# A change to a kernel

A Trainium2 kernel in raw Bass. Each change is traced through the code before it is run; then its result is given, and at the end why.

## The inputs

From the reference program:

~~~python
D_MODEL = 1024
BATCH = 1
SEQ = 128
DEPTH = 2
DEC_BATCH = 1
DEC_SEQ = 256
PAST_LEN = 128
GRID_W = 64
N_MIXERS = 2
N_HGRN_LAYERS = (DEPTH + 1) // 2
N_ATTN_LAYERS = DEPTH // 2
HGRN_HEADS = D_MODEL // 128
HGRN_DK = D_MODEL // HGRN_HEADS
HGRN_DV = D_MODEL // HGRN_HEADS
HGRN_CHUNK = 32
DIFF_HEADS = 8
DIFF_QK_DIM = D_MODEL // (2 * DIFF_HEADS)
DIFF_V_DIM = D_MODEL // DIFF_HEADS
ROPE_THETA = 10000.0
Q_BLOCK = 128
MOE_GROUPS = 4
MOE_EXPERTS_PER_GROUP = 4
MOE_N_EXPERTS = MOE_GROUPS * MOE_EXPERTS_PER_GROUP
MOE_TOP_K = 2
MOE_D_FF = D_MODEL // 2
EPS = 1e-6
kernel_name = "hybrid_hgrn2_diffattn_hmoe_diffusion_step"
~~~

The reference program's inputs, by name, type and shape:

~~~text
x_prompt: float32 [1, 128, 1024]
x_sample: float32 [1, 256, 1024]
c: float32 [1, 1024]
cache_k: float32 [1, 1, 128, 8, 2, 64]
cache_v: float32 [1, 1, 128, 8, 128]
state_hgrn: float32 [1, 1, 2, 8, 128, 128]
c_ctx: float32 [1024]
norm_g: float32 [2, 2, 1024]
w_ada: float32 [2, 1024, 6144]
b_ada: float32 [2, 6144]
hgrn_w_in: float32 [1, 1024, 5120]
hgrn_lb_logits: float32 [1, 2, 1024]
hgrn_onorm_g: float32 [1, 128]
hgrn_w_out: float32 [1, 1024, 1024]
attn_w_qkv: float32 [1, 1024, 3072]
attn_qn_g: float32 [1, 64]
attn_kn_g: float32 [1, 64]
attn_lambda: float32 [1, 4, 64]
attn_subln_g: float32 [1, 128]
attn_w_out: float32 [1, 1024, 1024]
moe_w_group: float32 [2, 1024, 4]
moe_b_group: float32 [2, 4]
moe_w_expert: float32 [2, 1024, 16]
moe_b_expert: float32 [2, 16]
moe_w_gate: float32 [2, 16, 1024, 512]
moe_w_up: float32 [2, 16, 1024, 512]
moe_w_down: float32 [2, 16, 512, 1024]
~~~

## The kernel

This version passes the check below. Parts that the changes do not touch are left out, as marked.

~~~python
from contextlib import ExitStack
import numpy as np
import concourse.bass as bass
from concourse import mybir
ALU = mybir.AluOpType
ACT = mybir.ActivationFunctionType
F32 = mybir.dt.float32
I32 = mybir.dt.int32
U8 = mybir.dt.uint8
X_AXIS = mybir.AxisListType.X
P = 128
D = 1024
KC = D // P
T = 3
TOK = T * P
HEADS = 8
LEVELS = 7
PAIRED = 5
EXPERTS = 16
GROUPS = 4
SLOTS = 64
PAIRS = EXPERTS // 2
DFF = 512
EPS = 1e-6
DQK = 64
GRID_W = 64
# ... lines 27 to 35 stand in the diff
    for name, n in (("ident", P), ("tri", P), ("iota", P), ("ones", P),
                    ("rope", 2 * 2 * DQK), ("over", 5), ("first", 4), ("base", EXPERTS), ("pad", 1)):
        CONST[name] = (at, at + n)
        at += n
    return at
N_CONST = const_layout()
def shape_constants():
# ... lines 43 to 47 left out
    put("ident", np.eye(P))
    put("tri", i[:, None] < i[None, :])
    put("iota", np.tile(i % SLOTS, (P, 1)))
    put("ones", np.ones((P, P)))
    half = DQK // 2
# ... lines 53 to 62 left out
    put("over", np.tile(np.arange(1, 6) * SLOTS, (P, 1)))
    put("first", np.tile([4, 3, 2, 1], (P, 1)))
    put("base", np.tile(np.arange(EXPERTS) * SLOTS, (P, 1)))
# ... lines 66 to 76 left out
class Chain:
    def __init__(self, eng, sem):
        self.eng, self.sem, self.n, self.turn = eng, sem, 0, 0
    def __call__(self, ins):
        self.n += 1
        ins.then_inc(self.sem, 1)
        self.eng.wait_ge(self.sem, self.turn + self.n)
def trunk(nc, a, out):
    with ExitStack() as ctx:
        def sb(name, shape, dt=F32, within=ctx):
            return within.enter_context(nc.sbuf_tensor(name, shape, dt))
        def sem(name):
            return ctx.enter_context(nc.semaphore(name))
        ring = [sb(f"ring{s}", [P, 4096]) for s in range(RING)]
        x = sb("x", [P, T, D])
        xn = sb("xn", [P, T, D])
        uT = sb("uT", [P, KC, TOK])
        gates = sb("gates", [P, 2, D])
# ... lines 95 to 111 left out
        lam = sb("lam", [P, 8])
        ssq = sb("ssq", [P, T * HEADS])
        bank = [ctx.enter_context(nc.psum_tensor(f"bank{b}", [P, 512], F32)) for b in range(8)]
        def const(name):
            return con[:, CONST[name][0]:CONST[name][1]]
        ident, tri, iota, ones = const("ident"), const("tri"), const("iota"), const("ones")
# ... lines 118 to 121 left out
            return ring[slot][:, :].rearrange("p (k f n) -> p k f n", k=KC, f=4)
        def down_rows(slot):
            return ring[slot][:, :].rearrange("p (g j n) -> p g j n", g=2, j=2)
        full = [[sem(f"full{n}_{s}") for s in range(RING)] for n in range(2)]
        used = [[sem(f"used{n}_{s}") for s in range(RING)] for n in range(2)]
# ... lines 127 to 133 stand in the diff
            mean_ready=("mean", 0, 3), o_mean=("mean", 1, 3), mean2=("mean", 2, 3),
            root=("root", 0, 3), o_root=("root", 1, 3), root2=("root", 2, 3),
            xn_ready=("xn_ready", 0, 6), xn2_ready=("xn_ready", 3, 6),
            xT_done=("xT_done", 0, 24), oT_done=("xT_done", 8, 24), xT2_done=("xT_done", 16, 24),
            uT_act=("uT_act", 0, 12), oT_act=("uT_act", 4, 12), uT2_act=("uT_act", 8, 12),
# ... lines 139 to 141 left out
            gate_mm=("gate_mm", 0, 8), gate_ready=("gate_ready", 0, 8), out_mm=("out_mm", 0, 6),
            x_updated=("x_updated", 0, 6), logit_mm=("logit_mm", 0, 1), logit_biased=("logit_biased", 0, 1),
            logit_T=("logit_T", 0, 1), group_centred=("group_centred", 0, 1), group_exp=("group_exp", 0, 1),
            expert_centred=("expert_centred", 0, 1), expert_exp=("expert_exp", 0, 1), selected=("selected", 0, 1),
            rank_mm=("rank_mm", 0, 1), h_T=("h_T", 0, 6), h_act=("h_act", 0, 3), h_dve=("h_dve", 0, 3))
# ... lines 147 to 154 stand in the diff
        def need(eng, n, name, count):
            _, before, each = signals[name]
            eng.wait_ge(S[n][name], count + before + n * each)
        hg = {k: sem(f"hg_{k}") for k in (
            "states_in", "qzz", "q_ready", "zf_ready", "zb_ready", "v_ready",
# ... lines 160 to 167 stand in the diff
        uses_before = [[5, 5, 2, 2, 5, 5], [3, 3, 3, 3, 4, 4]]
        full_before = [[80, 80, 32, 32, 272, 272], [48, 48, 48, 48, 64, 64]]
        def hgrn_memory(stack):
            def t(name, shape, dt=F32):
                return sb("hg_" + name, shape, dt, stack)
            return dict(raw=t("raw", [P, 2, 512]), s0=t("s0", [P, 2 * HEADS, P]), sout=t("sout", [P, 2 * HEADS, P]),
                        q=t("q", [P, 2, TOK]), ff=t("ff", [P, 2, TOK]), kf=t("kf", [P, 2, TOK]),
                        fb=t("fb", [P, 2, TOK]), kb=t("kb", [P, 2, TOK]), kd=t("kd", [P, TOK]),
                        qaf=t("qaf", [P, TOK]), qab=t("qab", [P, TOK]), tf=t("tf", [P, TOK]), tb=t("tb", [P, TOK]),
                        att=t("att", [P, TOK]), v=t("v", [P, 2, T, P]), kbT=t("kbT", [P, 4, P]),
                        s1=t("s1", [P, 2, P]), sg=t("sg", [P, 2, 512]))
        def attn_memory(stack):
            def t(name, shape, dt=F32):
                return sb("at_" + name, shape, dt, stack)
            return dict(raw=t("raw", [P, 2, 512]), qT=t("qT", [P, HEADS, T, P]), kT=t("kT", [P, HEADS, 4, P]),
                        v=t("v", [P, T + 1, D]))
        def moe_memory(stack):
            def t(name, shape, dt=F32):
                return sb("moe_" + name, shape, dt, stack)
            return dict(h=t("h", [P, T, D]), own=t("own", [P, T, D]), lT=t("lT", [20, TOK]), lg=t("lg", [P, T, 20]),
                        r=t("r", [P, T, EXPERTS + 2]), sel=t("sel", [P, T, EXPERTS]),
                        sel2=t("sel2", [P, 2, T, EXPERTS]), place=t("place", [P, 2, T, EXPERTS]),
# ... lines 190 to 195 stand in the diff
                        sg=t("sg", [P, 2, 256]), hh=t("hh", [P, 2, 256]), hT=t("hT", [P, 2, 2, P]),
                        oe=t("oe", [P, 2, 512]))
        mem = {}
        for key, make in (("hgrn", hgrn_memory), ("attn", attn_memory), ("moe0", moe_memory)):
# ... lines 200 to 206 stand in the diff
        AT["ck"] = xn[:, 2, :]
        at_tmp = uT[:, :, :].rearrange("p k t -> p (k t)")
        AT["rt"] = AT["raw"][:, 0, :]
        AT["probs"] = at_tmp[:, 0:1536].rearrange("p (b c n) -> p b c n", b=2, c=2)
        AT["a"] = at_tmp[:, 1536:2304].rearrange("p (b n) -> p b n", b=2)
        AT["aT"] = at_tmp[:, 2304:3072].rearrange("p (b n) -> p b n", b=2)
# ... lines 213 to 220 left out
        def expert_passes(eng, n, before, body, after=None):
            def whole(p, base):
                before(p)
                body(0, base, True, False)
                with eng.Fori(1, PAIRS - 1) as i:
                    body(i, base + i, False, False)
                body(PAIRS - 1, base + (PAIRS - 1), False, True)
                if after is not None:
                    after(p)
            whole(0, 0)
            count = passes(eng, n)
            with eng.If(count > 1):
                with eng.Fori(1, count) as p:
                    whole(p, p * PAIRS)
            return count
        block = ctx.enter_context(nc.Block())
        @block.sync
        def _(sp):
# ... lines 239 to 253 left out
            def experts(n):
                def body(i, it, first, last):
                    for slot, (name, e) in enumerate((("moe_w_gate", 0), ("moe_w_up", 0), ("moe_w_gate", 1),
                                                      ("moe_w_up", 1), ("moe_w_down", 0), ("moe_w_down", 1))):
                        sp.wait_ge(used[n][slot], it + uses_before[n][slot])
# ... lines 259 to 287 left out
            for b in range(4):
                sp.wait_ge(used[0][b], count * PAIRS + uses_before[0][b])
                ada(1, b, b, 0)
            for b in range(2):
                sp.wait_ge(used[0][4 + b], count * PAIRS + uses_before[0][4 + b])
# ... lines 293 to 301 left out
            sp.wait_ge(S[1]["added"], count * T)
# ... lines 303 to 306 left out
        def _(pe):
            mm = nc.tensor.matmul
# ... lines 309 to 332 left out
            def gate(n, raw, which):
                for q in range(4):
                    need(pe, n, "diag", 4 * which + q + 1)
                    mm(bank[q][:, :], ones, raw[:, q % 2, :], start=True, stop=True).then_inc(S[n]["gate_mm"], 1)
# ... lines 337 to 364 left out
            def experts(n):
# ... lines 366 to 396 left out
                def full_slot(slot, it):
                    pe.wait_ge(full[n][slot], it * 16 + (full_before[n][slot] + 16))
                def gather(half, it):
                    if half == 0:
                        pe.wait_ge(s["onehot"], it + 1)
                    for k in range(4):
                        for t in range(T):
                            last = mm(bank[half][:, k * P:(k + 1) * P],
# ... lines 405 to 407 left out
                def gate_up(e, part, it):
                    slot = 2 * e + part
                    full_slot(slot, it)
                    for k in range(KC):
                        for g in range(2):
                            last = mm(bank[2 + e][64 * g:64 * g + 64, 256 * part:256 * part + 256],
                                      m["xe"][:, k, 64 * e:64 * e + 64],
                                      cols(slot)[:, k, 256 * g:256 * g + 256],
                                      start=(k == 0), stop=(k == KC - 1))
                    last.then_inc(used[n][slot], 1)
                def down(it):
                    full_slot(4, it)
                    full_slot(5, it)
                    pe.wait_ge(s["oe_ready"], it * 2)
                    for half in range(2):
                        for g in range(2):
                            for j in range(2):
                                for e in range(2):
                                    last = mm(bank[5 + 2 * half][64 * e:64 * e + 64, :],
# ... lines 427 to 429 left out
                                    if half == 1 and g == 1 and j == 1:
                                        last.then_inc(used[n][4 + e], 1)
                        if half == 0:
                            last.then_inc(s["oe_mm"], 1)
# ... lines 434 to 442 stand in the diff
                    for e in range(2):
                        for j in range(2):
                            turned = nc.tensor.transpose(
                                bank[4][:, 256 * e + j * P:256 * e + (j + 1) * P],
                                m["hh"][:, e, :].rearrange("p (c two) -> p two c", two=2)[:, j, :], ident)
                    turned.then_inc(s["hT_done"], 1)
                    if not last:
# ... lines 450 to 460 stand in the diff
            pe.wait_ge(c_ready, 1)
            raw = HG["raw"]
            modulation(0, raw, [(b, b, 0) for b in range(4)])
            to_features(0, xn, "xn_ready", T, "x")
            def proj(h, b, turn, part):
                w = head_cols(4 + b)
                if part == 0:
                    pe.wait_ge(full[0][4 + b], turn * 64 + 64)
                if part < 6:
                    f = (0, 2, 3)[part // 2]
                    to = bank[part // 2]
                    if part % 2 == 0:
                        pe.wait_ge((hg["q_ready"], hg["zf_ready"], hg["zb_ready"])[part // 2], h)
                    for k in range(4 * (part % 2), 4 * (part % 2) + 4):
                        last = mm(to[:, 0:TOK], w[:, k, f, :], uT[:, k, :], start=(k == 0), stop=(k == KC - 1))
                    if part % 2 == 1:
                        last.then_inc(hg["qzz"], 1)
                else:
                    if part == 6:
                        pe.wait_ge(hg["v_ready"], h)
                    tiles, ks = {6: ((0, 1), range(KC)), 7: ((2,), range(4)), 8: ((2,), range(4, KC))}[part]
                    for t in tiles:
                        for k in ks:
                            last = mm(bank[3][:, t * P:(t + 1) * P], uT[:, k, t * P:(t + 1) * P], w[:, k, 1, :],
                                      start=(k == 0), stop=(k == KC - 1))
                    if part == 8:
                        last.then_inc(used[0][4 + b], 1)
            def tiles3(to, lhs, rhs):
                for t in range(T):
                    last = mm(to[:, t * P:(t + 1) * P], lhs[:, t * P:(t + 1) * P], rhs[:, t * P:(t + 1) * P],
                              start=True, stop=True)
                return last
            def blocks3(to, lhs, rhs, size):
                for t in range(T):
                    for g in range(P // size):
                        here = slice(t * P + g * size, t * P + (g + 1) * size)
# ... lines 497 to 506 left out
            def scan(h, b, turn, following, before):
# ... lines 508 to 543 left out
                pe.wait_ge(hg["v_ready"], h + 1)
# ... lines 545 to 548 left out
                pe.wait_ge(hg["o_out"], h)
# ... lines 550 to 553 left out
                for t, (sf, sbk) in ((1, (HG["s0"][:, h, :], HG["s1"][:, 1, :])),
                                     (2, (HG["s1"][:, 0, :], HG["s0"][:, h + HEADS, :]))):
                    to, here = bank[7][:, t * P:(t + 1) * P], slice(t * P, (t + 1) * P)
# ... lines 557 to 603 left out
            def turn_heads(m):
                pe.wait_ge(at["normed"], m + 1)
                if m >= 2:
                    pe.wait_ge(at["qkT"], m - 1)
# ... lines 608 to 610 left out
                last.then_inc(at["turned"], 1)
            for m, slot in enumerate((4, 5, 0, 1, 2, 3)):
                pe.wait_ge(full[1][slot], 16 if slot >= 4 else 32)
                for t in range(T):
                    b = 3 * m + t
                    if b >= 2:
                        if b - 2 < 12:
                            pe.wait_ge(at["normed"], b - 1)
                        else:
                            pe.wait_ge(at["v_ready"], b - 2 - 12 + 1)
# ... lines 621 to 623 left out
                    last.then_inc(at["proj"], 1)
# ... lines 625 to 627 left out
            pe.wait_ge(at["v_ready"], 6)
            pe.wait_ge(at["qkT"], 12)
            modulation(1, raw, [(4 + b, slot, turn) for b, (slot, turn) in enumerate(
                ((4, 1), (5, 1), (0, 2), (1, 2), (2, 2), (3, 2), (4, 2), (5, 2)))])
            pe.wait_ge(at["cache_in"], 32)
# ... lines 633 to 645 left out
            def scores(u):
                h, t = units[u]
                lo, hi = key_tiles(t)
                if u >= 3:
                    pe.wait_ge(at["probs"], u - 2)
# ... lines 651 to 653 left out
                last.then_inc(at["scores"], 1)
            def turn_probs(u):
                h, t = units[u]
                lo, hi = key_tiles(t)
                pe.wait_ge(at["diff"], u + 1)
# ... lines 659 to 661 left out
                last.then_inc(at["aT"], 1)
            def attend(u):
                h, t = units[u]
                lo, hi = key_tiles(t)
                pe.wait_ge(at["aT_ready"], u + 1)
                if u >= 1:
                    pe.wait_ge(at["o_out"], u)
# ... lines 669 to 671 left out
                last.then_inc(at["av"], 1)
# ... lines 673 to 689 left out
        def _(act):
            A = nc.scalar.activation
            def squares(n, name):
                for t in range(T):
                    A(xn[:, t, :], x[:, t, :], ACT.Square, accum_out=stat[:, 0, t:t + 1]).then_inc(S[n][name], 1)
            def root(n, ready, name, count=T, row=1):
                need(act, n, ready, 1)
                A(stat[:, 2, 0:count], stat[:, row, 0:count], ACT.Sqrt).then_inc(S[n][name], 1)
            def modulate(n, done, name, banks=(0, 1, 2, 3)):
                for k in range(0, KC, 2):
                    need(act, n, done, k + 1)
                    for c, lo, hi in COND:
                        last = A(uT[:, k, lo * P:hi * P], bank[banks[k % 4]][:, lo * P:hi * P], ACT.Identity,
                                 bias=mod[:, 0, k, c:c + 1], scale=mod[:, 1, k, c:c + 1])
                    last.then_inc(S[n][name], 1)
            def raw_out(n, raw, b, to, slot, uses, turned):
                act.wait_ge(used[n][slot], uses)
                if turned is not None:
                    need(act, n, "mod_T", turned)
                A(raw[:, b, :], bank[to][:, :], ACT.Copy).then_inc(S[n]["mod_raw"], 1)
            def gate_out(n, base, banks=(0, 1, 2, 3)):
                for c in range(2):
                    for half in range(2):
                        q = 2 * c + half
                        need(act, n, "gate_mm", base + q + 1)
                        A(gates[:, c, 512 * half:512 * half + 512], bank[banks[q]][:, :], ACT.Copy)\
                            .then_inc(S[n]["gate_ready"], 1)
            def turned_out(n):
                for k in range(0, KC, 2):
                    need(act, n, "oT_done", k + 1)
                    A(uT[:, k, :], bank[k % 4][:, 0:TOK], ACT.Identity, scale=head_gain[:, n:n + 1])\
                        .then_inc(S[n]["oT_act"], 1)
            def experts(n):
                s, m = S[n], MOE
                squares(n, "squares2")
                root(n, "mean2", "root2")
                modulate(n, "xT2_done", "uT2_act")
                for q in range(0, 6, 2):
                    need(act, n, "h_T", q + 1)
                    A(permuted(q // 2, 0), bank[q % 4][:, :].rearrange("p (j q k) -> p j q k", j=4, k=KC), ACT.Copy)\
                        .then_inc(s["h_act"], 1)
                need(act, n, "group_centred", 1)
                A(m["t4"][:, 1, :, :], m["t4"][:, 0, :, :], ACT.Exp).then_inc(s["group_exp"], 1)
                need(act, n, "expert_centred", 1)
                A(m["t4"][:, 6, :, :], m["t4"][:, 5, :, :], ACT.Exp).then_inc(s["expert_exp"], 1)
# ... lines 735 to 744 stand in the diff
                        rows(it + 1)
                    act.wait_ge(s["hT_done"], it + 1)
                    A(m["hT"][:, :, :, :].rearrange("p e j n -> p (e j n)"), bank[4][:, :], ACT.Copy)\
# ... lines 748 to 769 stand in the diff
            act.dma_start(small_rows[0:32, :], a["norm_g"].rearrange("l n (k p) -> (l n k) p", p=P)).then_inc(small_in, 16)
            act.dma_start(bias_rows[:, :], a["b_ada"].rearrange("l (k p) -> (l k) p", p=P)).then_inc(small_in, 16)
            act.wait_ge(c_in, 32)
            A(c_sig[:, :, :], c_raw[:, :, :], ACT.Sigmoid).then_inc(c_sigmoid, 1)
            act.wait_ge(x_in, 32)
            squares(0, "squares")
            root(0, "mean_ready", "root")
# ... lines 777 to 780 left out
            def head_out(h, b, heads_done):
# ... lines 782 to 784 left out
                A(HG["q"][:, b, :], bank[0][:, 0:TOK], ACT.Copy).then_inc(hg["q_ready"], 1)
                act.wait_ge(hg["qzz"], h * 3 + 2)
                A(HG["ff"][:, b, :], bank[1][:, 0:TOK], ACT.Sigmoid)
                A(HG["kf"][:, b, :], bank[1][:, 0:TOK], ACT.Sigmoid, scale=-1.0).then_inc(hg["zf_ready"], 1)
                act.wait_ge(hg["qzz"], h * 3 + 3)
                A(HG["fb"][:, b, :], bank[2][:, 0:TOK], ACT.Sigmoid)
                A(HG["kb"][:, b, :], bank[2][:, 0:TOK], ACT.Sigmoid, scale=-1.0).then_inc(hg["zb_ready"], 1)
            def rest_out(h, b, turn):
                act.wait_ge(hg["kbT"], h + 1)
                A(HG["kbT"][:, :, :], bank[6][:, :], ACT.Copy).then_inc(hg["kbT_ready"], 1)
# ... lines 795 to 807 left out
            for m in range(6):
                act.wait_ge(hg["g_mm"], m + 1)
                if m >= 2:
                    act.wait_ge(hg["gated"], m - 1)
                A(HG["sg"][:, m % 2, :], bank[4 + m % 2][:, :], ACT.Silu).then_inc(hg["silu_g"], 1)
# ... lines 813 to 820 left out
            act.dma_start(AT["v"][:, T, :], a["cache_v"][0, 0].rearrange("p h d -> p (h d)")).then_inc(at["cache_in"], 16)
# ... lines 822 to 828 left out
            act.dma_start(AT["ck"], a["cache_k"][0, 0].rearrange("p h c d -> p (h c d)")).then_inc(at["cache_in"], 16)
            for b in range(18):
                act.wait_ge(at["proj"], b + 1)
                if b < 12:
                    if b >= 2:
                        act.wait_ge(at["turned"], b - 1)
                    A(AT["sq"][:, b % 2, :], bank[b % 2][:, :], ACT.Square).then_inc(at["squares"], 1)
                    act.wait_ge(at["meansq"], b + 1)
                    A(stat[:, 2, 0:8], stat[:, 1, 0:8], ACT.Sqrt).then_inc(at["root"], 1)
                else:
                    half, t = divmod(b - 12, T)
                    A(AT["v"][:, t, 512 * half:512 * half + 512], bank[b % 2][:, :], ACT.Copy).then_inc(at["v_ready"], 1)
                if 1 <= b <= 12:
                    m = b - 1
                    part, rest = divmod(m, 6)
                    half, t = divmod(rest, T)
                    act.wait_ge(at["turned"], m + 1)
                    dst = AT["qT"] if part == 0 else AT["kT"]
                    A(dst[:, 4 * half:4 * half + 4, t, :], bank[6 + m % 2][:, :].rearrange("p (j n) -> p j n", j=4),
                      ACT.Copy).then_inc(at["qkT"], 1)
            act.wait_ge(at["v_ready"], 6)
# ... lines 850 to 854 left out
            for half in range(2):
                act.wait_ge(at["ckT"], half + 1)
                A(AT["kT"][:, 4 * half:4 * half + 4, T, :], bank[6 + half][:, :].rearrange("p (j n) -> p j n", j=4),
                  ACT.Copy).then_inc(at["ckT_ready"], 1)
            gate_out(1, 0)
            act.wait_ge(at["lam_sum"], 1)
            A(lam[:, 2:4], lam[:, 0:2], ACT.Exp).then_inc(at["lam_exp"], 1)
            units = [(h, t) for h in range(HEADS) for t in range(T)]
            def turned_probs(u):
                n = P if units[u][1] == 0 else 3 * P
                act.wait_ge(at["aT"], u + 1)
                if u >= 2:
                    act.wait_ge(at["av"], u - 1)
                A(AT["aT"][:, u % 2, 0:n], bank[6][:, 0:n], ACT.Copy).then_inc(at["aT_ready"], 1)
            def head_squares(u):
                h, t = units[u]
                act.wait_ge(at["o_out"], u + 1)
                if u >= 8:
                    act.wait_ge(at["ssq"], u - 7)
                A(AT["raw"][:, u // 4 % 2, P * (u % 4):P * (u % 4 + 1)], xn[:, t, h * P:(h + 1) * P], ACT.Square,
                  accum_out=ssq[:, 8 * t + h:8 * t + h + 1]).then_inc(at["ssq"], 1)
            for u, (h, t) in enumerate(units):
                n = P if t == 0 else 3 * P
                act.wait_ge(at["negmax"], u + 1)
                if u >= 2:
                    act.wait_ge(at["diff"], u - 1)
# ... lines 881 to 884 left out
                last.then_inc(at["probs"], 1)
# ... lines 886 to 899 left out
        def _(dve):
# ... lines 901 to 912 left out
            def block_columns(n, blk, to, count):
# ... lines 914 to 917 left out
                v.tensor_tensor(adaln[:, blk, :, :], adaln[:, blk, :, :], bias, ALU.add).then_inc(S[n]["mod_cols"], 1)
# ... lines 919 to 948 left out
            def update_x(n, tmp):
                for m in range(6):
                    half, t = divmod(m, T)
                    c = 0 if t == 0 else 1
                    here = slice(512 * half, 512 * half + 512)
# ... lines 954 to 957 left out
                    v.tensor_tensor(x[:, t, here], x[:, t, here], tmp[:, m % 2, :], ALU.add).then_inc(S[n]["x_updated"], 1)
            def head_mean(n, sums):
                v.tensor_scalar(stat[:, 1, 0:24], sums, 1.0 / P, EPS, ALU.mult, ALU.add).then_inc(S[n]["o_mean"], 1)
# ... lines 961 to 976 left out
            def experts(n):
# ... lines 978 to 983 left out
                v.tensor_scalar(m["lT"][:, :], bank[4][0:20, 0:TOK], br[:, n:n + 1], None, ALU.add).then_inc(s["logit_biased"], 1)
# ... lines 985 to 1024 left out
                own(v.tensor_scalar(m["r"][:, :, 0:16], m["r"][:, :, 0:16], NOT_HERE, None, ALU.add))
                own(v.tensor_reduce(m["nf"][:, 0:1], bank[6][:, 48:64], X_AXIS, ALU.max))
                own(v.tensor_scalar(m["nf"][:, 1:6], const("over"), m["nf"][:, 0:1], None, ALU.is_lt))
                own(v.tensor_reduce(m["nf"][:, 6:7], m["nf"][:, 1:6], X_AXIS, ALU.add))
                own(v.tensor_scalar(m["nf"][:, 7:8], m["nf"][:, 6:7], 1.0, None, ALU.add))
                v.tensor_copy(m["npass"][:, :], m["nf"][:, 7:8]).then_inc(s["passes_ready"], 1)
                def onehots(pair):
                    for t in range(T):
                        rr = m["r"][:, t, bass.ds(pair * 2, 2)]
                        last = v.tensor_tensor(m["g"][:, t, :, :], iota[:, 0:SLOTS].unsqueeze(1).broadcast_to([P, 2, SLOTS]),
                                               rr.unsqueeze(2).broadcast_to([P, 2, SLOTS]), ALU.is_equal)
                    last.then_inc(s["onehot"], 1)
                def places():
                    need(dve, n, "group_exp", 1)
                    need(dve, n, "expert_exp", 1)
                    own(v.tensor_reduce(t1[:, 4, :], t4[:, 1, :, :], X_AXIS, ALU.add))
                    own(v.tensor_tensor(t4[:, 10, :, :], t4[:, 6, :, :], t4[:, 11, :, :], ALU.mult))
                    own(v.tensor_reduce(t1[:, 5, :], t4[:, 10, :, :], X_AXIS, ALU.add))
# ... lines 1043 to 1045 left out
                    for j, onehot in ((0, 7), (1, 9)):
                        for t in range(T):
                            own(v.tensor_tensor(m["sel2"][:, j, t, :].rearrange("p (g j) -> p g j", g=4),
                                                t4[:, 2, t, :].unsqueeze(2).broadcast_to([P, 4, 4]),
                                                t4[:, onehot, t, :].unsqueeze(1).broadcast_to([P, 4, 4]), ALU.mult))
                    for j in range(2):
                        own(v.tensor_tensor(m["place"][:, j, :, :], m["sel2"][:, j, :, :], m["r"][:, :, 0:16], ALU.mult))
                    own(v.tensor_reduce(m["rank"][:, :, :], m["place"][:, :, :, :], X_AXIS, ALU.add))
                    base = const("base").unsqueeze(1).broadcast_to([P, T, EXPERTS])
                    for j in range(2):
                        own(v.tensor_tensor(m["place"][:, j, :, :], m["sel2"][:, j, :, :], base, ALU.mult))
                    own(v.tensor_reduce(m["first_row"][:, :, :], m["place"][:, :, :, :], X_AXIS, ALU.add))
# ... lines 1058 to 1063 stand in the diff
                        turn[0] += 1
                        ins.then_inc(s["placed"], 1)
                        dve.wait_ge(s["placed"], p * PLACED + turn[0])
                    flat = {k: m[k][:, :, :].rearrange("p j t -> p (j t)")
                            for k in ("rank", "first_row", "pw", "here", "below", "rowf", "row", "hw")}
                    if not isinstance(p, int):
                        v.tensor_scalar(flat["rank"], flat["rank"], float(SLOTS), None, ALU.subtract)\
                            .then_inc(s["shifted"], 1)
                        dve.wait_ge(s["shifted"], p * 2)
                    then(v.tensor_scalar(flat["here"], flat["rank"], 0.0, None, ALU.is_ge))
                    then(v.tensor_scalar(flat["below"], flat["rank"], float(SLOTS), None, ALU.is_lt))
                    then(v.tensor_tensor(flat["here"], flat["here"], flat["below"], ALU.mult))
                    then(v.tensor_tensor(flat["hw"], flat["pw"], flat["here"], ALU.mult))
                    then(v.tensor_tensor(flat["rowf"], flat["rank"], flat["first_row"], ALU.add))
                    then(v.tensor_tensor(flat["rowf"], flat["rowf"], flat["here"], ALU.mult))
                    then(v.tensor_copy(flat["row"], flat["rowf"]))
                def rows(it):
                    dve.wait_ge(s["gathered"], it * 2 + 2)
                    v.tensor_copy(m["xe"][:, 4:8, :], bank[1][:, :].rearrange("p (k n) -> p k n", k=4)).then_inc(s["xe_dve"], 1)
                at_pass = [0]
                def before(p):
                    if not isinstance(p, int):
                        v.tensor_scalar(m["r"][:, :, 0:16], m["r"][:, :, 0:16], float(SLOTS), None, ALU.subtract)\
                            .then_inc(s["shifted"], 1)
                        dve.wait_ge(s["shifted"], p * 2 - 1)
                    at_pass[0] = p
                    onehots(0)
                    rows(p * PAIRS)
                def body(i, it, first, last):
                    if not last:
                        onehots(i + 1)
                    if first:
# ... lines 1096 to 1101 stand in the diff
                        v.tensor_tensor(m["hh"][:, e, :], m["sg"][:, e, :], bank[2 + e][:, 256:512], ALU.mult)\
                            .then_inc(s["h_ready"], 1)
                    if not last:
                        rows(it + 1)
# ... lines 1106 to 1119 stand in the diff
            v.tensor_tensor(cT[:, :, 0:2].rearrange("p k c -> p c k"), c_raw[:, :, :], c_sig[:, :, :], ALU.mult)\
                .then_inc(c_ready, 1)
            own(v.memset(HG["att"][:, :], 0.0))
            dve.wait_ge(small_T, 1)
            own(v.tensor_copy(small[:, :], bank[4][:, 0:32]))
            own(v.tensor_copy(bias_col[:, :], bank[4][:, 32:128]))
            mean(0, "squares", "mean_ready")
            normalise(0, "root", "xn_ready")
# ... lines 1128 to 1133 left out
            def take(src, m):
                mask = masks[:, m, :].unsqueeze(1).broadcast_to([P, T, P])
                return v.copy_predicated(HG["att"][:, :].rearrange("p (t n) -> p t n", t=T), mask,
                                         src[:, 0:TOK].rearrange("p (t n) -> p t n", t=T))
            def scan(h, b, turn, before):
# ... lines 1139 to 1142 left out
                v.tensor_copy(HG["v"][:, b, :, :], bank[3][:, 0:TOK].rearrange("p (t n) -> p t n", t=T)).then_inc(hg["v_ready"], 1)
                dve.wait_ge(hg["zf_ready"], h + 1)
                v.tensor_tensor(qaf[:, :], q, ff, ALU.mult).then_inc(hg["qa_f"], 1)
                sizes = [TOK >> n for n in range(LEVELS + 1)]
# ... lines 1147 to 1151 left out
                if before is not None:
# ... lines 1153 to 1187 left out
                v.scalar_tensor_tensor(HG["s1"][:, 1, :], HG["s0"][:, h + HEADS, :], HG["tb"][:, 380:381],
                                       bank[6][:, 3 * P:4 * P], ALU.mult, ALU.add).then_inc(hg["states"], 1)
                dve.wait_ge(hg["o_done"], h + 1)
                v.tensor_copy(xn[:, :, bass.ds(h * P, P)], bank[7][:, 0:TOK].rearrange("p (t n) -> p t n", t=T))\
                    .then_inc(hg["o_out"], 1)
# ... lines 1193 to 1201 left out
            dve.wait_ge(hg["o_out"], 8)
# ... lines 1203 to 1205 left out
            for m in range(6):
                half, t = divmod(m, T)
                here = xn[:, t, 512 * half:512 * half + 512]
                dve.wait_ge(hg["silu_g"], m + 1)
                v.tensor_tensor(here, here, HG["sg"][:, m % 2, :], ALU.mult).then_inc(hg["gated"], 1)
# ... lines 1211 to 1230 left out
            v.tensor_reduce(lam[:, 0:2], lt, X_AXIS, ALU.add).then_inc(at["lam_sum"], 1)
# ... lines 1232 to 1235 left out
            for b in range(12):
                part, rest = divmod(b, 6)
# ... lines 1238 to 1240 left out
                dve.wait_ge(at["squares"], b + 1)
                own(v.tensor_reduce(stat[:, 0, 0:groups], by_group(sq), X_AXIS, ALU.add))
                v.tensor_scalar(stat[:, 1, 0:groups], stat[:, 0, 0:groups], 1.0 / DQK, EPS, ALU.mult, ALU.add)\
                    .then_inc(at["meansq"], 1)
                dve.wait_ge(at["root"], b + 1)
# ... lines 1246 to 1264 left out
                last.then_inc(at["normed"], 1)
# ... lines 1266 to 1269 left out
            dve.wait_ge(at["lam_exp"], 1)
# ... lines 1271 to 1273 left out
            def maxima(u):
                n = P if units[u][1] == 0 else 3 * P
                e = 4 * (u % 2)
                dve.wait_ge(at["scores"], u + 1)
# ... lines 1278 to 1280 left out
                v.tensor_scalar(stat[:, 0, e:e + 2], stat[:, 2, e:e + 2], -DQK ** -0.5, None, ALU.mult)\
                    .then_inc(at["negmax"], 1)
            def difference(u):
                n = P if units[u][1] == 0 else 3 * P
                e = 4 * (u % 2)
                probs = AT["probs"][:, u % 2, :, 0:n]
                dve.wait_ge(at["probs"], u + 1)
                if u >= 2:
                    dve.wait_ge(at["o_out"], u - 1)
# ... lines 1290 to 1292 left out
                if u >= 2:
                    dve.wait_ge(at["aT"], u - 1)
                v.scalar_tensor_tensor(AT["a"][:, u % 2, 0:n], probs[:, 1, :], stat[:, 2, 18 + e:19 + e], probs[:, 0, :],
                                       ALU.mult, ALU.add).then_inc(at["diff"], 1)
            def attended(u):
                h, t = units[u]
                e = 4 * (u % 2)
                dve.wait_ge(at["av"], u + 1)
                v.tensor_scalar(xn[:, t, h * P:(h + 1) * P], bank[7][:, 0:P], stat[:, 2, 16 + e:17 + e], None,
                                ALU.mult).then_inc(at["o_out"], 1)
# ... lines 1303 to 1312 left out
            dve.wait_ge(at["o_out"], len(units))
            dve.wait_ge(at["ssq"], len(units))
# ... lines 1315 to 1324 left out
        def _(pool):
            g = nc.gpsimd
            def scan(h, b):
# ... lines 1328 to 1330 left out
                g.tensor_tensor(HG["kd"][:, :], HG["kf"][:, b, :], kb, ALU.add).then_inc(hg["kd"], 1)
                g.tensor_tensor(HG["qab"][:, :], q, fb, ALU.mult).then_inc(hg["qa_b"], 1)
                tot, lo = fb, 0
                for n in range(LEVELS):
                    half, blocks = 1 << n, TOK >> (n + 1)
# ... lines 1336 to 1344 left out
                    g.tensor_tensor(qv[:, :, 0, :], qv[:, :, 0, :],
                                    pair[:, :, 1].unsqueeze(2).broadcast_to([P, blocks, half]), ALU.mult)
                    g.tensor_tensor(kv[:, :, 1, :], kv[:, :, 1, :],
                                    pair[:, :, 0].unsqueeze(2).broadcast_to([P, blocks, half]), ALU.mult)\
# ... lines 1349 to 1361 left out
            for i in range(4):
                scan(i * 2, 0)
                scan(i * 2 + 1, 1)
            def experts(n):
# ... lines 1366 to 1372 stand in the diff
                        for j, to in ((0, m["own"]), (1, xn)):
# ... lines 1374 to 1379 stand in the diff
                    with pool.Fori(1, count) as p:
                        collect(p)
            meet(pool, 0)
            experts(0)
# ... lines 1384 to 1390 left out
_OUTS = [("y_prompt", (1, P, D)), ("y_sample", (1, 2 * P, D)), ("new_k", (1, 1, P, HEADS, 2, DQK)),
         ("new_v", (1, 1, P, HEADS, P)), ("new_state", (1, 1, 2, HEADS, P, P))]
def kernel(**inputs):
# ... lines 1394 to 1402 left out
    for name, value in data.items():
        v = _np.ascontiguousarray(value)
        arrays[f"in_{name}"] = v
        aps[name] = nc.dram_tensor(f"in_{name}", v.shape, _mybir.dt.from_np(v.dtype), kind="ExternalInput").ap()
    for name, shape in _OUTS:
        outs[name] = nc.dram_tensor(f"out_{name}", shape, _mybir.dt.float32, kind="ExternalOutput").ap()
# ... lines 1409 to 1411 left out
~~~

## The check

Each version is built for the chip and then run in the instruction-level simulator with its race detector on. The run must end, and the outputs must be finite and agree with the reference within bounds. A version can fail by a data race, a semaphore race, a deadlock, NaN or inf, wrong values, a read of memory that it has not written, or a refusal by the build. The simulator fills memory that was never written with NaN and refuses most reads of bytes that still belong to an earlier tile. The race detector takes semaphore waits and drains, with what follows from them, as order. Queue order serves between TensorE's matmuls and transposes, except in the row-tile case below; on another engine it does not order a compute instruction's write after an earlier compute instruction's read, whatever the distance. It also counts as data races, when nothing orders them, two engines on one PSUM bank and 32-partition quadrant, reads included; two matmuls from different row tiles of one tiling mode into one bank and quadrant; and two Pool instructions in which different Q7 cores both read or both write the same 16 partitions, the cores being counted from each operand's start partition. A wait on an engine's compute instruction covers its earlier compute instructions. Most reads of SBUF or PSUM bytes last written under another tensor's name are refused, padding included.

## Change 1, to the kernel above

~~~diff
--- before.py
+++ after.py
@@ -27,9 +27,13 @@
 LAYER_IDX = 1
 LAM_INIT = 0.8 - 0.6 * float(np.exp(-0.3 * LAYER_IDX))
 NOT_HERE = 1000.0
-PLACED = 7 + 2 * T
+ROWS_PLACED, LAST_WEIGHTED = 7, 8
+PLACED = LAST_WEIGHTED + 4 * T
+LAST_MM = 1 + T
+WRITES = PAIRS - 1
 RING = 6
 COND = [(0, 0, 1), (1, 1, 3)]
+LAST_BANKS = [(6, 4), (2, 3), (0, 1)]
 CONST = {}
 def const_layout():
     at = 0
@@ -127,7 +131,7 @@
         own_dve = [sem(f"own_dve{n}") for n in range(2)]
         phase = sem("phase")
         x_in, mask_in, small_in, c_in, late_in = sem("x_in"), sem("mask_in"), sem("small_in"), sem("c_in"), sem("late_in")
-        c_ready, c_sigmoid, zeroed = sem("c_ready"), sem("c_sigmoid"), sem("zeroed")
+        c_ready, c_sigmoid = sem("c_ready"), sem("c_sigmoid")
         small_T = sem("small_T")
         signals = dict(
             squares=("squares", 0, 6), squares2=("squares", 3, 6),
@@ -147,8 +151,8 @@
         shared = {name: sem(name) for name in sorted({v[0] for v in signals.values()})}
         S = [{k: sem(f"{k}{n}") for k in (
             "passes_ready", "onehot", "oe_mm", "shifted", "gathered", "xe_act", "xe_dve", "silu",
-            "h_ready", "hT_done", "hT_ready", "oe_ready", "oe_out", "all_out", "rows0", "rows1", "rows2",
-            "scaled", "placed", "added",
+            "h_ready", "hT_done", "hT_ready", "oe_ready", "oe_out", "rows0", "rows1", "rows2",
+            "placed", "row_added", "added", "wc_ready", "last_mm",
         )} for n in range(2)]
         for n in range(2):
             S[n].update({name: shared[v[0]] for name, v in signals.items()})
@@ -160,8 +164,8 @@
             "totals", "kd", "qa_f", "qa_b", "lev_f", "lev_b", "free_f", "free_b", "att", "kbT", "kbT_ready", "state_mm",
             "states", "o_done", "o_out", "silu_g", "g_mm", "gated", "state_out")}
         at = {k: sem(f"at_{k}") for k in (
-            "cache_in", "proj", "squares", "meansq", "root", "normed", "turned", "qkT", "v_ready", "k_stage",
-            "scores", "negmax", "probs", "diff", "aT", "aT_ready", "av", "o_out", "ssq", "lam_sum", "lam_exp", "lam",
+            "cache_in", "proj", "squares", "meansq", "root", "normed", "turned", "qkT", "v_ready",
+            "scores", "negmax", "probs", "diff", "aT", "aT_ready", "av", "o_out", "ssq", "lam_sum", "lam_exp",
             "ckT", "ckT_ready", "o_ready", "out")}
         y_out = sem("y_out")
         LATE = 16 * 13
@@ -190,6 +194,7 @@
                         rank=t("rank", [P, 2, T]), first_row=t("first_row", [P, 2, T]), pw=t("pw", [P, 2, T]),
                         here=t("here", [P, 2, T]), below=t("below", [P, 2, T]), rowf=t("rowf", [P, 2, T]),
                         row=t("row", [P, 2, T], I32), hw=t("hw", [P, 2, T]), flag=t("flag", [P, 2]),
+                        last_w=t("last_w", [P, 2, T, 2]), gw=t("gw", [P, T, 2, SLOTS]), wc=t("wc", [P, TOK]),
                         t4=t("t4", [P, 12, T, 4]), t16=t("t16", [P, T, 4, 4]), t1=t("t1", [P, 8, T]),
                         npass=t("npass", [P, 1], I32), nf=t("nf", [P, 8]),
                         g=t("g", [P, T, 2, SLOTS]), xe=t("xe", [P, KC, P]),
@@ -200,7 +205,7 @@
             with ExitStack() as stack:
                 mem[key] = make(stack)
         mem["moe1"] = mem["moe0"]
-        expert_rows = [nc.dram_tensor(f"expert_rows{n}", (EXPERTS, SLOTS, D), F32, kind="Internal").ap() for n in range(2)]
+        expert_rows = [nc.dram_tensor(f"expert_rows{n}", (2 * WRITES, SLOTS, D), F32, kind="Internal").ap() for n in range(2)]
         HG, AT, MOE = mem["hgrn"], mem["attn"], mem["moe0"]
         AT["sq"] = xn[:, 0, :].rearrange("p (b n) -> p b n", b=2)
         AT["kp"] = xn[:, 1, :].rearrange("p (b n) -> p b n", b=2)
@@ -434,9 +439,15 @@
                 def body(i, it, first, last):
                     pe.wait_ge(s["xe_act"], it + 1)
                     pe.wait_ge(s["xe_dve"], it + 1)
-                    for e in range(2):
-                        for part in range(2):
-                            gate_up(e, part, it)
+                    gate_up(0, 0, it)
+                    gate_up(0, 1, it)
+                    if last:
+                        pe.wait_ge(s["placed"], at_pass[0] * PLACED + LAST_WEIGHTED)
+                        for t in range(T):
+                            turned = nc.tensor.transpose(bank[0][:, t * P:(t + 1) * P], m["gw"][:, t, :, :], ident)
+                        turned.then_inc(s["last_mm"], 1)
+                    gate_up(1, 0, it)
+                    gate_up(1, 1, it)
                     if not last:
                         gather(0, it + 1)
                     pe.wait_ge(s["h_ready"], it * 2 + 2)
@@ -450,11 +461,21 @@
                         gather(1, it + 1)
                     pe.wait_ge(s["hT_ready"], it + 1)
                     down(it)
+                at_pass = [0]
                 def before(p):
+                    at_pass[0] = p
                     base = p * PAIRS
                     gather(0, base)
                     gather(1, base)
-                expert_passes(pe, n, before, body)
+                def after(p):
+                    pe.wait_ge(s["wc_ready"], p + 1)
+                    pe.wait_ge(s["oe_ready"], p * (2 * PAIRS) + 2 * PAIRS)
+                    for t in range(T):
+                        for half in range(2):
+                            mine = mm(bank[LAST_BANKS[t][half]][:, :], m["wc"][:, t * P:(t + 1) * P], m["oe"][:, half, :],
+                                      start=True, stop=True)
+                        mine.then_inc(s["last_mm"], 1)
+                expert_passes(pe, n, before, body, after)
             pe.wait_ge(small_in, 48)
             nc.tensor.transpose(bank[4][:, 0:32], small_rows[:, :], ident[0:32, 0:32])
             nc.tensor.transpose(bank[4][:, 32:128], bias_rows[:, :], ident[0:96, 0:96]).then_inc(small_T, 1)
@@ -735,10 +756,16 @@
                 def rows(it):
                     act.wait_ge(s["gathered"], it * 2 + 1)
                     A(m["xe"][:, 0:4, :], bank[0][:, :], ACT.Copy).then_inc(s["xe_act"], 1)
+                at_pass = [0]
                 def before(p):
+                    at_pass[0] = p
                     rows(p * PAIRS)
                 def body(i, it, first, last):
+                    written = at_pass[0] * WRITES + i
                     for e in range(2):
+                        if last and e == 1:
+                            act.wait_ge(s["last_mm"], at_pass[0] * LAST_MM + 1)
+                            A(m["wc"][:, :], bank[0][:, 0:TOK], ACT.Copy).then_inc(s["wc_ready"], 1)
                         act.wait_ge(used[n][2 * e + 1], it + (uses_before[n][2 * e + 1] + 1))
                         A(m["sg"][:, e, :], bank[2 + e][:, 0:256], ACT.Silu).then_inc(s["silu"], 1)
                     if not last:
@@ -748,22 +775,16 @@
                         .then_inc(s["hT_ready"], 1)
                     act.wait_ge(s["oe_mm"], it + 1)
                     if not isinstance(it, int) or it > 0:
-                        act.wait_ge(s["oe_out"], it * 16)
+                        act.wait_ge(s["oe_out"], written * 16)
                     A(m["oe"][:, 0, :], bank[5][:, :], ACT.Copy).then_inc(s["oe_ready"], 1)
                     for slot in (4, 5):
                         act.wait_ge(used[n][slot], it + (uses_before[n][slot] + 1))
                     A(m["oe"][:, 1, :], bank[7][:, :], ACT.Copy).then_inc(s["oe_ready"], 1)
-                    act.wait_ge(s["oe_ready"], it * 2 + 2)
-                    act.dma_start(expert_rows[n][bass.ds(i * 2, 2), :, :],
-                                  m["oe"][:, :, :].rearrange("p b n -> p (b n)")).then_inc(s["oe_out"], 16)
-                def after(p):
-                    act.wait_ge(s["oe_out"], p * (16 * PAIRS) + 16 * PAIRS)
-                    A(m["flag"][:, 0:1], ones[:, 0:1], ACT.Copy).then_inc(s["all_out"], 1)
-                    for t in range(T):
-                        act.wait_ge((s["rows0"], s["rows1"], s["rows2"])[t], p * 32 + 32)
-                        A(m["own"][:, t, :], m["own"][:, t, :], ACT.Copy, scale=m["hw"][:, 0, t:t + 1])\
-                            .then_inc(s["scaled"], 1)
-                expert_passes(act, n, before, body, after)
+                    if not last:
+                        act.wait_ge(s["oe_ready"], it * 2 + 2)
+                        act.dma_start(expert_rows[n][bass.ds(i * 2, 2), :, :],
+                                      m["oe"][:, :, :].rearrange("p b n -> p (b n)")).then_inc(s["oe_out"], 16)
+                expert_passes(act, n, before, body)
             act.dma_start(c_raw[:, 0, :], a["c_ctx"].rearrange("(p k) -> p k", k=KC)).then_inc(c_in, 16)
             act.dma_start(c_raw[:, 1, :], a["c"][0].rearrange("(p k) -> p k", k=KC)).then_inc(c_in, 16)
             act.dma_start(con[:, :], a["const_f"]).then_inc(small_in, 16)
@@ -1058,6 +1079,13 @@
                     for j, onehot in ((0, 7), (1, 9)):
                         own(v.tensor_tensor(t4[:, 3, :, :], t4[:, 10, :, :], t4[:, onehot, :, :], ALU.mult))
                         own(v.tensor_reduce(m["pw"][:, j, :], t4[:, 3, :, :], X_AXIS, ALU.add))
+                        own(v.tensor_tensor(m["last_w"][:, j, :, :], m["sel2"][:, j, :, EXPERTS - 2:EXPERTS],
+                                            m["pw"][:, j, :].unsqueeze(2).broadcast_to([P, T, 2]), ALU.mult))
+                    own(v.tensor_tensor(m["last_w"][:, 0, :, :], m["last_w"][:, 0, :, :], m["last_w"][:, 1, :, :], ALU.add))
+                    flat = {k: m[k][:, :, :].rearrange("p j t -> p (j t)") for k in ("first_row", "pw", "here")}
+                    own(v.tensor_scalar(flat["here"], flat["first_row"], float(2 * WRITES * SLOTS), None, ALU.is_lt))
+                    own(v.tensor_tensor(flat["pw"], flat["pw"], flat["here"], ALU.mult))
+                    own(v.tensor_tensor(flat["first_row"], flat["first_row"], flat["here"], ALU.mult))
                 def rows_of_pass(p):
                     turn = [0]
                     def then(ins):
@@ -1096,6 +1124,13 @@
                         if isinstance(it, int):
                             places()
                         rows_of_pass(at_pass[0])
+                    if last:
+                        dve.wait_ge(s["onehot"], it + 1)
+                        for t in range(T):
+                            weighted = v.tensor_tensor(m["gw"][:, t, :, :], m["g"][:, t, :, :],
+                                                       m["last_w"][:, 0, t, :].unsqueeze(2).broadcast_to([P, 2, SLOTS]),
+                                                       ALU.mult)
+                        weighted.then_inc(s["placed"], 1)
                     for e in range(2):
                         dve.wait_ge(used[n][2 * e + 1], it + (uses_before[n][2 * e + 1] + 1))
                         dve.wait_ge(s["silu"], it * 2 + (e + 1))
@@ -1106,14 +1141,25 @@
                 def after(p):
                     for t in range(T):
                         c = 0 if t == 0 else 1
-                        other = xn[:, t, :]
-                        dve.wait_ge(s["scaled"], p * T + (t + 1))
-                        v.scalar_tensor_tensor(other, other, m["hw"][:, 1, t:t + 1], m["own"][:, t, :],
-                                               ALU.mult, ALU.add).then_inc(s["placed"], 1)
-                        dve.wait_ge(s["placed"], p * PLACED + (8 + 2 * t))
+                        own_row, other = m["own"][:, t, :], xn[:, t, :]
+                        dve.wait_ge((s["rows0"], s["rows1"], s["rows2"])[t], p * 32 + 32)
+                        v.tensor_scalar(own_row, own_row, m["hw"][:, 0, t:t + 1], None, ALU.mult).then_inc(s["placed"], 1)
+                        dve.wait_ge(s["placed"], p * PLACED + (LAST_WEIGHTED + 3 * t + 1))
+                        v.scalar_tensor_tensor(other, other, m["hw"][:, 1, t:t + 1], own_row, ALU.mult, ALU.add)\
+                            .then_inc(s["placed"], 1)
+                        dve.wait_ge(s["placed"], p * PLACED + (LAST_WEIGHTED + 3 * t + 2))
                         v.tensor_tensor(other, other, gates[:, c, :], ALU.mult).then_inc(s["placed"], 1)
-                        dve.wait_ge(s["placed"], p * PLACED + (9 + 2 * t))
-                        v.tensor_tensor(x[:, t, :], x[:, t, :], other, ALU.add).then_inc(s["added"], 1)
+                    for t in range(T):
+                        c = 0 if t == 0 else 1
+                        dve.wait_ge(s["last_mm"], p * LAST_MM + (t + 2))
+                        for half in range(2):
+                            here = slice(512 * half, 512 * half + 512)
+                            gated = v.tensor_tensor(m["own"][:, t, here], bank[LAST_BANKS[t][half]][:, :], gates[:, c, here],
+                                                    ALU.mult)
+                        gated.then_inc(s["placed"], 1)
+                        dve.wait_ge(s["placed"], p * PLACED + (LAST_WEIGHTED + 3 * T + t + 1))
+                        dve.wait_ge(s["row_added"], p * T + (t + 1))
+                        v.tensor_tensor(x[:, t, :], x[:, t, :], m["own"][:, t, :], ALU.add).then_inc(s["added"], 1)
                 expert_passes(dve, n, before, body, after)
             own(v.memset(cT[:, :, :], 0.0))
             dve.wait_ge(c_sigmoid, 1)
@@ -1366,7 +1412,7 @@
                 s, m = S[n], MOE
                 table = expert_rows[n].rearrange("e c d -> (e c) d")
                 def collect(p):
-                    pool.wait_ge(s["all_out"], p + 1)
+                    pool.wait_ge(s["oe_out"], p * (16 * WRITES) + 16 * WRITES)
                     g.tensor_tensor(m["flag"][:, 1:2], ones[:, 0:1], ones[:, 0:1], ALU.mult)
                     pool.drain()
                     for t in range(T):
@@ -1374,6 +1420,9 @@
                             g.indirect_dma_start(to[:, t, :], None, table,
                                                  bass.IndirectOffsetOnAxis(ap=m["row"][:, j, t:t + 1], axis=0))\
                                 .then_inc((s["rows0"], s["rows1"], s["rows2"])[t], 16)
+                    for t in range(T):
+                        pool.wait_ge(s["placed"], p * PLACED + (LAST_WEIGHTED + 3 * t + 3))
+                        g.tensor_tensor(x[:, t, :], x[:, t, :], xn[:, t, :], ALU.add).then_inc(s["row_added"], 1)
                 collect(0)
                 count = passes(pool, n)
                 with pool.If(count > 1):
~~~

### Trace

1. Hunks in order.
- Constants: `PLACED` becomes 8+4·3 = 20, `LAST_MM` = 4, `WRITES` = 7, and `LAST_BANKS` names PSUM banks 6, 4, 2, 3, 0, 1.
- Semaphores: `zeroed`, `all_out`, `scaled`, `k_stage` and `lam` go; `row_added`, `wc_ready` and `last_mm` come, one per layer.
- MoE memory: `last_w`, `gw` and `wc` are added before `t4`.
- `expert_rows` shrinks to 14 experts of 64 rows.
- PE: in the last body it transposes `gw` into bank 0; `after` multiplies `wc` by `oe`.
- ACT: copies bank 0 to `wc`, skips the last DMA, loses `after`.
- DVE `places`: builds `last_w`, masks `pw` and `first_row`.
- DVE body and `after`: write `gw`, scale the rows, add the last pair's product.
- Pool: waits on `oe_out`, then adds `xn` into `x`.

2. Counts of `placed`. `rows_of_pass` calls `then` seven times, giving 7. `weighted.then_inc(s["placed"], 1)` gives 8. Three increments per t in the first loop of `after` give 17, and one per t in the second loop gives 20 = `PLACED`. PE waits for 20p+8, Pool for 20p+11, 14, 17, and DVE's last waits are for 20p+18, 19, 20. All match. `last_mm` takes 1+3 = 4 per pass; ACT waits for 4p+1 and DVE for 4p+2..4. `oe_ready` takes 2·8 = 16 per pass, and PE waits for 16p+16. `row_added` and `added` take 3 each per pass.

3. `oe_out`. Bodies 0..6 each issue one DMA, so a pass gives 7·16 = 112. With p=0: i=1 waits for 16, i=6 for 96, i=7 for (0+7)·16 = 112. In pass 1, i=0 waits for 112. At most one DMA is therefore in flight, so the Trainium skill's DMA page warning about two DMAs sharing one semaphore does not bite. Pool waits for 112p+112, which is every write. The largest slice is `bass.ds(12, 2)`, inside 14.

4. Can pass p+1 overwrite `expert_rows` while Pool's gathers of pass p still read? ACT no longer waits on the `rows` semaphores. DVE's `after(p)` waits for `p * 32 + 32` on each; DVE's `h_ready` of pass p+1 comes after that; PE waits for `h_ready`, ACT for `hT_done`, and only then does ACT issue its DMA. The same chain covers `m["row"]`, `own` and `xn` before the next `collect`. Closed.

5. Does Pool read `row` after it is written? `all_out` is gone. The `oe_out` increments of body 0 follow `hT_done`, hence `h_ready`, and DVE issues that after `rows_of_pass` in the first body. Closed.

6. Values. Experts 14 and 15 have `first_row` 896 and 960. `here` = (`first_row` < 2·7·64 = 896) is 0 for them, so `pw` and `first_row` become 0, but `last_w` took `pw` earlier. `rowf` is then rank·here, at most 63, a written row of a 896-row table, weighted by `hw` = 0. For the other experts nothing changes. In later passes `places` does not run again and `last_w` stays, while `g` is rebuilt from the shifted `r`. Each intermediate write is under `own(`, which waits.

7. Matmul shapes. `gw[:, t]` is token by (e, slot) and its transpose is slot by token, so `wc[:, t*P:(t+1)*P]` is lhsT with K = 128 slots and M = 128 tokens. `oe[:, half, :]` holds partition 64e+slot by 512 features. The product is token by 512 features, exactly one bank. Multiplying by `gates` and adding to `x` gives the remaining term. The transpose takes a three-dimensional, contiguous `gw` slice; whether the builder insists on two dimensions is not printed.

8. PSUM banks. Bank 0 at the transpose: PE has passed `pe.wait_ge(s["xe_act"], it + 1)`, so ACT has read it, and the last body gathers nothing more. In `after`, bank 0 is free by `wc_ready`; bank 1 by `xe_dve`; banks 2 and 3 by `h_ready`, with Silu before it; bank 4 by `hT_ready`; bank 6 was read by DVE (`bank[6][:, 48:64]`) before the first `onehot`. Next pass, `gather(0, base)` waits for an `onehot` that DVE issues after `after(p)`, so DVE's reads of all six banks are covered. The DVE multiply has one PSUM and one SBUF input, which is legal.

9. Could the last body deadlock? DVE issues `weighted` before its `e` loop and needs only `onehot` = 8p+8, already issued. PE runs `gate_up(0, ...)`, the transposes, then `gate_up(1, ...)`. ACT does Silu for e=0, then waits for `last_mm`. DVE's `after` waits on Pool's rows, Pool then waits on `placed` up to 17, all of which DVE issues before waiting on `row_added`. No cycle.

10. Same-engine and cross-engine reuse. `own_row` is read by `scalar_tensor_tensor` and waited for before `gated` overwrites it. Pool writes `x` after DVE's third `placed`, and DVE updates `x` only after `row_added`. `g` is rewritten by the next `onehots(0)` after DVE waits on later `placed` counts. `gw` and `wc` are reused only after `last_mm` has been seen. `oe` is overwritten in pass p+1 after `oe_mm`, which covers PE's earlier products. Closed.

11. Bytes. MoE grows by 48+1536+1536 = 3120, to about 47.6 KB, still below the roughly 54 KiB of `hgrn_memory` in the same place, so no space is lost. The shift moves `oe` from about 40404..44500 to about 43524..47620. `AT["v"][:, T, :]` lies at 32768+12288 = 45056..49152 of the same region. So `oe` now overlaps the bytes that ACT fills with `a["cache_v"]`, where before it ended short of them.

12. Does anything hold that DMA behind PE's reads of `oe`? ACT's `experts` has no wait after the last `oe_ready` that covers PE's reads of `oe`. The eight lines before the DMA are left out. A rendezvous exists for this purpose (`meet(pool, 0)` before `experts(0)`, with semaphore `phase`), and the other AT tensors already overlay MoE ones such as `h` and `own`, so the layout needs such a fence somewhere. Whether it stands before this DMA is not printed, so this stays an open risk, not a finding.

13. Removed names. `all_out` and `scaled` lose their printed increments and waits in this diff. `zeroed`, `k_stage` and `lam` have no printed use as semaphores; a use in a left-out line would fail the build. The semaphore total falls: six added, seven removed.

14. Weighing. No printed line gives a fault. The riskiest new access is PE's read of `oe` in `after`: inside the passes it is closed by `oe_ready` and the next `oe_mm`; at the layer's end it rests on an unprinted fence, and failing that a data race would come first. The forecast is a pass.

Verdict before the run: it passes the check (chance of passing: 74 in 100).

### Result

The version passed the check.

## Why change 1 passed

A near version produced NaN or inf:

~~~text
NonfiniteError: expert_rows0 has 18432 nan elements, 14.0625% of the runs that the gather moves
~~~

From that version to this one:

~~~diff
--- before.py
+++ after.py
@@ -206,5 +206,5 @@
                 mem[key] = make(stack)
         mem["moe1"] = mem["moe0"]
-        expert_rows = [nc.dram_tensor(f"expert_rows{n}", (EXPERTS, SLOTS, D), F32, kind="Internal").ap() for n in range(2)]
+        expert_rows = [nc.dram_tensor(f"expert_rows{n}", (2 * WRITES, SLOTS, D), F32, kind="Internal").ap() for n in range(2)]
         HG, AT, MOE = mem["hgrn"], mem["attn"], mem["moe0"]
         AT["sq"] = xn[:, 0, :].rearrange("p (b n) -> p b n", b=2)
@@ -1083,4 +1083,8 @@
                                             m["pw"][:, j, :].unsqueeze(2).broadcast_to([P, T, 2]), ALU.mult))
                     own(v.tensor_tensor(m["last_w"][:, 0, :, :], m["last_w"][:, 0, :, :], m["last_w"][:, 1, :, :], ALU.add))
+                    flat = {k: m[k][:, :, :].rearrange("p j t -> p (j t)") for k in ("first_row", "pw", "here")}
+                    own(v.tensor_scalar(flat["here"], flat["first_row"], float(2 * WRITES * SLOTS), None, ALU.is_lt))
+                    own(v.tensor_tensor(flat["pw"], flat["pw"], flat["here"], ALU.mult))
+                    own(v.tensor_tensor(flat["first_row"], flat["first_row"], flat["here"], ALU.mult))
                 def rows_of_pass(p):
                     turn = [0]
~~~

The change stops storing the last pair: under `if not last:` the bodies issue DMAs only for i = 0 to 6, so experts 14 and 15 never reach `expert_rows`. The easiest break was a token routed there: its row index would be 896 or more, which nothing writes.

`places` closes this. `flat["here"]` is `first_row` < 2·7·64 = 896. It multiplies both `pw` and `first_row`, so for such a token `rowf` becomes `rank` times `here`: a row from 0 to 63, which body 0's DMA writes, with `hw` = 0. The contribution itself survives because `last_w` copied `pw` before the mask and travels through `gw`, `wc` and `last_mm`.

The near version lacked the mask and kept `EXPERTS` blocks of rows. Its message fits: 18432 elements are 18 rows of 1024, and 14.0625% of 128 rows is 18, so likely one 128-token gather met 18 tokens of the last pair. Masking only the weight would still have gathered unwritten rows. The deciding rule is in the check's text and the message: memory never written holds NaN.

Pool's `pool.wait_ge(s["oe_out"], p * (16 * WRITES) + 16 * WRITES)`, 112 per pass, ensures that the seven stores have landed.

On a chip. No chip run of this version is shown, and a pass in the simulator leaves that open.

The trace in hindsight. The forecast was right. Step 6 decided it: index at most 63, weight 0, `last_w` taken earlier. The near run confirms that this mask is needed. Step 3's 112 and step 2's 20 recount correctly. 

Step 14 ranked PE's read of `oe` above the masked index, and that read rested on left-out lines. Steps 11 and 12 left open whether the `cache_v` DMA waits for it; the byte ranges recount to about 43524..47620 against 45056..49152, and the pass settles that the checker saw no race there, though the ordering line is not printed. Step 13's doubt about removed names is settled by the build. Step 7's doubt about the transpose's three-dimensional operand is settled too: the builder accepted it.

To carry over. When a change stops writing part of a table that an indirect gather reads, check that every index into the missing rows is redirected to written rows as well as given zero weight, and that the true weight was saved before the mask.
